# A change to a kernel

A Trainium2 kernel in raw Bass. Each change is traced through the code before it is run; then its result is given, and at the end why.

## The inputs

From the reference program:

~~~python
D_MODEL = 1024
BATCH = 1
SEQ = 512
DEPTH = 1
CHUNK = 64
Q_BLOCK = 128
N_MEM = 256
EPS = 1e-6
SB_HD = 128
SB_HEADS = D_MODEL // SB_HD
SB_W = SB_HEADS * SB_HD
ML_HEADS = 4
ML_HD = D_MODEL // ML_HEADS
ML_W = ML_HEADS * ML_HD
X_HEADS = 4
X_HD = D_MODEL // X_HEADS
X_W = X_HEADS * X_HD
CONV_W = 4
D_FF = 4 * D_MODEL
N_BRANCH = 3
IN_SIZES = (SB_W, SB_W, SB_W, ML_W, ML_W, ML_W, ML_W, ML_HEADS, ML_HEADS, X_W, N_BRANCH * D_MODEL)
IN_SPLITS = tuple(int(v) for v in np.cumsum(IN_SIZES)[:-1])
N_IN = int(sum(IN_SIZES))
GRID_W = 64
CTX_LEN = 256
N_BRANCH_2 = 4
MIX_WIDTH = D_MODEL // N_BRANCH_2
POOL_WINDOWS = (2, 4, 8, 16)
POOL_GROUPS = len(POOL_WINDOWS)
FNET_GROUPS = 4
HYENA_ORDER = 2
HYENA_BANDS = 16
HYENA_POS_DIM = 1 + 2 * HYENA_BANDS
HYENA_FILTER_HIDDEN = 64
HYENA_DECAY_TARGET = 1e-2
HYENA_FAST_DECAY = 0.3
HYENA_SLOW_DECAY = 1.5
HYENA_DECAY_SHIFT = 0.05
SHORT_CONV = 3
NA_HEAD_DIM = 64
NA_HEADS = MIX_WIDTH // NA_HEAD_DIM
NA_WIN_H = 8
def setup_inputs(seed=0):
    out = dict(first_inputs(seed))
    for name, value in second_inputs(seed + 1).items():
        if name != "x":
            out[name + "_2"] = value
    return out
def setup_inputs(seed=0):
    import zlib
    import numpy as np
    out = dict(_drawn_inputs(seed))
    spreads = {}
    factors = {'g_mix': 4.226,
     'b_gate': 8.0,
     'conv_b': 64.0,
     'ml_norm_g': 8.0,
     'g_mem': 8.0,
     'q_norm_g': 8.0,
     'k_norm_g': 8.0,
     'g_mlp': 3.335,
     'ctx_2': 6.533,
     'c_ctx_2': 3.08,
     'b_mod_2': 8.0,
     'norm1_g_2': 8.0,
     'norm2_g_2': 40.668,
     'pool_scale_2': 59.437,
     'hyena_conv_b_2': 29.659,
     'hyena_filt_w1_2': 6.187,
     'hyena_filt_b1_2': 8.0,
     'hyena_filt_w2_2': 5.972,
     'hyena_filt_b2_2': 8.0,
     'hyena_filt_w3_2': 5.218,
     'hyena_filt_b3_2': 39.774,
     'hyena_freq_2': 8.0,
     'na_rpb_2': 200.0,
     'ffn_conv_b_2': 200.0,
     'final_norm_g_2': 25.722}
    for name, (base, spread) in spreads.items():
        noise = np.random.default_rng([zlib.crc32(name.encode()), seed]).standard_normal(out[name].shape)
        drawn = base * np.exp(spread * noise) if base else spread * noise
        out[name] = jnp.asarray(drawn.astype(out[name].dtype))
    for name, factor in factors.items():
        out[name] = (out[name] * factor).astype(out[name].dtype)
    return out
~~~

## The kernel

This version passes the check below. Parts that the changes do not touch are left out, as marked.

~~~python
from contextlib import ExitStack
import numpy as np
import concourse.bass as bass
from concourse import mybir
F32 = mybir.dt.float32
F32R = mybir.dt.float32r
ALU = mybir.AluOpType
ACT = mybir.ActivationFunctionType
AX = mybir.AxisListType.X
P = 128
D = 1024
KT = D // P
S = 512
TT = S // P
M = 256
MT = M // P
EPS = 1e-6
SB_HEADS, SB_HD = 8, 128
ML_HEADS, ML_HD = 4, 256
X_HEADS, X_HD = 4, 256
FF_TILES = 4 * D // P
MIX = 256
GATES2 = 4
NA_HEADS, NA_HD = 4, 64
GRID = 64
# ... lines 26 to 30 left out
SLOTS = 4
# ... lines 32 to 37 left out
COL_AT, NCOLS = {}, 0
for _name, _n in COLS:
    COL_AT[_name] = NCOLS
# ... lines 41 to 72 left out
        self.prog, self.n, self.chunks = prog, n, chunks
        self.bodies, self.per, self.base, self.marks, self.heads = {}, {}, {}, {}, {}
class Engine:
    def __init__(self, prog, sem):
        self.prog, self.steps, self.counter = prog, [], Counter(sem)
    def do(self, emit, *waits, counter=None):
# ... lines 79 to 81 left out
        for w in waits:
# ... lines 83 to 86 left out
        if loop:
            waits = [w for w in waits if isinstance(w, Last) or w.loop is loop]
        def step(e, j):
            newest = {}
            for w in waits:
# ... lines 92 to 115 left out
        self.loop, self.marks, self.chunk = None, {}, 0
# ... lines 117 to 124 left out
    def mark(self, name, event):
        (self.loop.marks if self.loop else self.marks)[name] = event
        return event
    def last(self, name):
        if self.loop is None:
            return Last(self.marks.get(name))
        if name in self.loop.marks:
            return Last(self.loop.marks[name])
        return Last(self.marks.get(name), pending=self.loop, name=name)
# ... lines 134 to 137 left out
        first = self.chunk
        describe()
        assert self.chunk == first + chunks and chunks % SLOTS == 0
        self.chunk = first + chunks * n
# ... lines 142 to 145 left out
        for engine, body in loop.bodies.items():
# ... lines 147 to 161 left out
class Machine:
    def __init__(self, nc, total_chunks, stream):
        self.nc, self.prog, self.total, self.stream, self.loaded = nc, Program(), total_chunks, stream, 0
# ... lines 165 to 167 left out
        self.raw_in = [Counter(sem(f"raw_in{s}"), 16) for s in range(SLOTS)]
        self.hi_split, self.lo_split, self.used = (Counter(sem(n)) for n in ("hi_split", "lo_split", "chunk_used"))
        self.base = -(-nc.sbuf_base // 32) * 32 if isinstance(nc.sbuf_base, int) else 16896
        at = self.place
        self.raw = [at(f"raw{s}", 4 * s, [P, CHUNK]) for s in range(SLOTS)]
        self.whi = [at(f"whi{s}", 16 + 4 * s, [P, CHUNK], F32R) for s in range(SLOTS)]
        self.wlo = [at(f"wlo{s}", 32 + 4 * s, [P, CHUNK], F32R) for s in range(SLOTS)]
        self.bank = [nc.alloc_psum_tensor(f"bank{b}", [P, 512], F32) for b in range(8)]
    def place(self, name, kib, shape, dtype=F32):
        return self.nc.alloc_sbuf_tensor_at(name, shape, dtype, offset=self.base + int(kib * 1024))
# ... lines 178 to 182 left out
        raw = Event(self.raw_in[slot], 16 * (c // SLOTS + 1), loop, 16 * loop.chunks // SLOTS if loop else None)
        self.act.do(lambda e, j: e.activation(self.whi[slot][:], self.raw[slot][:], ACT.Copy),
                    raw, self.chunk_event(self.used, c - SLOTS), counter=self.hi_split)
    def take(self, matmuls, *waits):
        c, slot = self.prog.chunk, self.prog.chunk % SLOTS
        self.prog.chunk += 1
        if self.prog.loop or c + LEAD < self.total:
            self.split_high(c + LEAD)
        return self.pe.do(lambda e, j: matmuls(e, j, self.whi[slot], self.wlo[slot]),
                          self.chunk_event(self.lo_split, c), *waits, counter=self.used)
# ... lines 193 to 202 left out
    def load_chunks(self, upto):
        first, upto = self.loaded, min(upto, self.total)
        while self.loaded < min(SLOTS, upto) or (self.loaded < upto and self.loaded % SLOTS):
            c, s = self.loaded, self.loaded % SLOTS
            def one(e, _, c=c, s=s):
                if c >= SLOTS:
                    e.wait_ge(self.lo_split.sem, c - SLOTS + 1)
                e.dma_start(self.raw[s][:], self.stream[c]).then_inc(self.raw_in[s].sem, 16)
# ... lines 211 to 213 left out
        if rounds > 0:
            def many(e, _, first=self.loaded, rounds=rounds):
                with e.Fori(0, rounds) as j:
                    for s in range(SLOTS):
                        e.wait_ge(self.lo_split.sem, j * SLOTS + (first - SLOTS + s + 1))
                        e.dma_start(self.raw[s][:], self.stream[j * SLOTS + (first + s)]).then_inc(self.raw_in[s].sem, 16)
            self.sp.steps.append(many)
            self.loaded += rounds * SLOTS
        while self.loaded < upto:
            c, s = self.loaded, self.loaded % SLOTS
            def one(e, _, c=c, s=s):
                e.wait_ge(self.lo_split.sem, c - SLOTS + 1)
                e.dma_start(self.raw[s][:], self.stream[c]).then_inc(self.raw_in[s].sem, 16)
            self.sp.steps.append(one)
            self.loaded += 1
    def fetch(self, name, dst, src, *waits):
        self.load_chunks(self.prog.chunk + SLOTS)
        return self.sp.do(lambda e, j: e.dma_start(dst, src), *waits, counter=Counter(self.nc.alloc_semaphore(name), 16))
    def bank_free(self, b):
        return self.prog.last(f"bank{b} free")
    def free_bank(self, b, event):
        self.prog.mark(f"bank{b} free", event)
    def product_tile(self, b, hi, lo, *waits, kts=KT, cols=S, at=0, n=None):
        def mm(e, j, whi, wlo):
            out = self.bank[b][:, 0:cols]
            for k in range(kts):
                w = slice(k * P, (k + 1) * P)
                e.matmul(out, whi[:, w], hi[:, k, 0:cols], start=(k == 0), stop=False)
                e.matmul(out, whi[:, w], lo[:, k, 0:cols], start=False, stop=False)
                i = e.matmul(out, wlo[:, w], hi[:, k, 0:cols], start=False, stop=(k == kts - 1))
            return i
        return self.take(mm, self.bank_free(b), *waits)
    def product_rows(self, banks, hi, lo, k0, nk, width, total_k, *waits):
        def mm(e, j, whi, wlo):
            for t, b in enumerate(banks):
                tok = slice(t * P, (t + 1) * P)
                out = self.bank[b][:, 0:width]
                for n in range(nk):
                    k, w = k0 + n, slice(n * width, (n + 1) * width)
                    e.matmul(out, hi[:, k, tok], whi[:, w], start=(k == 0), stop=False)
                    e.matmul(out, lo[:, k, tok], whi[:, w], start=False, stop=False)
                    i = e.matmul(out, hi[:, k, tok], wlo[:, w], start=False, stop=(k == total_k - 1))
            return i
        if k0 == 0:
            waits = (*waits, *(self.bank_free(b) for b in banks))
        return self.take(mm, *waits)
    def split(self, hi, lo, src, *waits):
        a = self.act.do(lambda e, j: e.activation(hi(j), src(j), ACT.Copy), *waits)
        return self.dve.do(lambda e, j: e.tensor_tensor(lo(j), src(j), hi(j).bitcast(F32), ALU.subtract), a)
def program(nc, t):
# ... lines 264 to 266 left out
    prog, last, mark, place, bank = m.prog, m.prog.last, m.prog.mark, m.place, m.bank
    consts = place("consts", 48, [P, len(CONSTS), P])
    cols = place("cols", 53.5, [P, NCOLS])
    small = place("small", 55, [P, 256])
    C = {n: consts[:, i, :] for i, n in enumerate(CONSTS)}
    ident, ones = C["ident"], C["ones"]
    epsc = small[:, 255:256]
    def col(name, i=0):
# ... lines 275 to 282 stand in the diff
    got_x = m.fetch("in_x", x0[:], t["xT"])
    m.start_stream()
    eps_set = dve.do(lambda e, j: e.memset(epsc, EPS))
    def norm(src, n, hi, lo, gain, shift, sq, r, *ready):
# ... lines 287 to 297 left out
        for k in range(KT):
# ... lines 299 to 304 left out
            if shift is not None:
# ... lines 306 to 311 stand in the diff
        return Event(act.counter, act.counter.n)
    def pe_now():
        return Event(pe.counter, pe.counter.n)
    def used_now():
        return Event(m.used, m.used.n)
    sq = [place(f"sqa{i}", 120 + 2 * i, [P, S]) for i in range(2)]
    norm(x0, S, hhi, hlo, lambda k: col("g_mix", k), None, sq, place("ra", 124, [P, S]), got_x)
    h_ready = dve_now()
# ... lines 320 to 322 left out
    yhi, ylo = place("sb_yhi", 104, [P, KT, S], F32R), place("sb_ylo", 120, [P, KT, S], F32R)
# ... lines 324 to 327 left out
    def tiles_to(dst, scale, hi, lo, base=0, cols_=S, count=SLOTS):
        for u in range(count):
            b = prog.chunk % 4
            w = m.product_tile(b, hi, lo, h_ready, cols=cols_)
            ev = act.do(lambda e, j, u=u, b=b: e.activation(dst[:, j * SLOTS + (u + base), 0:cols_], bank[b][:, 0:cols_], ACT.Copy, scale=scale), w)
            m.free_bank(b, ev)
# ... lines 334 to 337 left out
        for tt in range(toks):
# ... lines 339 to 341 left out
    prog.loop_of(2, SLOTS, lambda: tiles_to(k_, 1.0, hhi, hlo))
    prog.loop_of(2, SLOTS, lambda: rows_to(hhi, hlo, 512, TT, lambda tt, ps, w: act.do(
# ... lines 344 to 349 stand in the diff
        return slice(CUT[c], CUT[c + 1])
    def diag(c):
        return slice(CUT[c], CUT[c] + P)
    def sb_head():
        ks = dve.do(lambda e, j: e.tensor_copy(kst[:], k_[:, j, :]), sb_in, last("sb kst read"))
        vs = dve.do(lambda e, j: e.tensor_copy(vst[:], v[:, :, bass.ds(j * P, P)]), sb_in, last("sb vst read"))
        for c in range(TT):
# ... lines 357 to 362 stand in the diff
        a = act.do(lambda e, j: e.activation(tmp[:], tmp[:], ACT.Ln, bias=1.0), a)
# ... lines 364 to 369 left out
        for c in range(TT):
# ... lines 371 to 377 left out
            r = pe.do(sums, s2)
# ... lines 379 to 392 stand in the diff
                b = prog.chunk % 4
                w = m.product_tile(b, hhi, hlo, h_ready)
                g = act.do(lambda e, j, b=b, half=half: e.activation(sig[half][:], bank[b][:], ACT.Sigmoid, bias=bias(j * 2 + half)),
                           w, last(f"sig{half} read"))
# ... lines 397 to 435 stand in the diff
            w = m.product_tile(b, hhi, hlo, h_ready)
# ... lines 437 to 444 left out
            a = act.do(lambda e, j, p=p: e.activation(csig[:], acc[p][:], ACT.Sigmoid), x, last("csig read"))
# ... lines 446 to 489 stand in the diff
    rden = small[:, 52:56]
    def ml_head():
# ... lines 492 to 495 left out
        for c in range(TT):
            def scores(e, j, c=c):
                for k in range(2):
                    i = e.matmul(bank[4 + c][:, 0:S - P * c], kst2[:, k, c * P:(c + 1) * P], mq[:, j * 2 + k, c * P:S],
                                 start=(k == 0), stop=(k == 1))
# ... lines 501 to 506 stand in the diff
            a = act.do(lambda e, j, c=c: e.activation(wgt[:, diag(c)], dg[:, c, :], ACT.Exp, bias=small[:, bass.ds(j + c * 4, 1)]),
                       d, ac, last("wgt read"))
            if c < TT - 1:
                a = act.do(lambda e, j, c=c: e.activation(wgt[:, CUT[c] + P:CUT[c + 1]], bank[3][:, (c + 1) * P:S], ACT.Exp,
                                                          bias=small[:, bass.ds(j + c * 4, 1)]))
# ... lines 512 to 517 left out
        for i in range(TT):
            def sums(e, j, i=i):
                for c in range(i + 1):
                    at = CUT[c] + (i - c) * P
# ... lines 522 to 538 stand in the diff
    def ml_out():
        for i in range(TT):
            x = dve.do(lambda e, j, i=i: e.tensor_scalar(hst[:, i, :], hm[:, j, i, :], small[:, bass.ds(j + (32 + i * 4), 1)], None, ALU.mult),
                       rms, last("hst turned"))
        for c in range(2):
# ... lines 544 to 549 left out
                                                                ALU.mult, ALU.mult), tr, v_read, last(f"row{c} read"))
            m.free_bank(4 + c, y)
# ... lines 552 to 558 stand in the diff
    xk = place("x_k", 128, [P, KT, M])
    xv = place("x_v", 136, [P, MT, D])
    xq = place("x_q", 144, [P, KT, S])
    xhi, xlo = place("x_yhi", 144, [P, KT, S], F32R), place("x_ylo", 160, [P, KT, S], F32R)
    xsq = place("x_sq", 176, [P, 2, S])
    xqst = place("x_qst", 180, [P, 2, S])
    xvst = place("x_vst", 184, [P, MT, X_HD])
    xp = place("x_p", 186, [P, TT, M])
    xpt = place("x_pt", 190, [P, MT, S])
    xr = place("x_r", 194, [P, S])
# ... lines 569 to 572 left out
    def mem_tiles(dst, hi, lo, ready, scale=None):
# ... lines 574 to 578 left out
    def mem_rows():
        for k0 in range(0, KT, 2):
            w = m.product_rows([0, 1], memhi, memlo, k0, 2, 512, KT, mem_ready)
# ... lines 582 to 595 stand in the diff
            return i
        s_ = pe.do(over_head, a, m.bank_free(4))
        a = act.do(lambda e, j: e.activation(xr[:, 0:M], bank[4][:, 0:M], ACT.Sqrt, bias=epsc, scale=1.0 / X_HD), s_, last("xr read"))
        m.free_bank(4, a)
        x = dve.do(lambda e, j: e.reciprocal(xr[:, 0:M], xr[:, 0:M]), a)
        for k in range(2):
# ... lines 602 to 608 stand in the diff
                    i = e.matmul(bank[5][:, tt:tt + 1], xsq[:, k, tt * P:(tt + 1) * P], ones[:, 0:1], start=(k == 0), stop=(k == 1))
            return i
# ... lines 611 to 617 stand in the diff
        qs = dve.do(lambda e, j: e.tensor_copy(xqst[:], xq[:, bass.ds(j * 2, 2), :]), rq_set, last("xqst read"))
        vs = dve.do(lambda e, j: e.tensor_copy(xvst[:], xv[:, :, bass.ds(j * X_HD, X_HD)]), last("xvst read"))
        for tt in range(TT):
# ... lines 621 to 623 left out
                return i
# ... lines 625 to 630 stand in the diff
            a = act.do(lambda e, j, tt=tt: e.activation(xp[:, tt, :], bank[4 + tt][:, 0:M], ACT.Exp, bias=nb[:, tt:tt + 1],
                                                        scale=small[:, bass.ds(j * 4 + (68 + tt), 1)], accum_out=rsum[:, tt:tt + 1]), x, last("xp read"))
# ... lines 633 to 635 left out
        for tt in range(TT):
            x2 = dve.do(lambda e, j, tt=tt: e.tensor_scalar(xp[:, tt, :], xp[:, tt, :], rinv[:, tt:tt + 1], None, ALU.mult), x)
        for mt in range(MT):
# ... lines 639 to 642 left out
            tr = pe.do(turn, x2, m.bank_free(4 + mt))
# ... lines 644 to 649 stand in the diff
                    i = e.matmul(bank[6 + c][:], xvst[:, mt, c * P:(c + 1) * P], xpt[:, mt, :], start=(mt == 0), stop=(mt == MT - 1))
                return i
            y = pe.do(out, a, vs, m.bank_free(6 + c))
# ... lines 653 to 660 stand in the diff
        def body():
            m.split(lambda j: hi[:, j, :], lambda j: lo[:, j, :], lambda j: src[:, j, :], *waits)
# ... lines 663 to 666 left out
    def add_tiles(hi, lo, ready, *waits):
        for u in range(SLOTS):
            b = prog.chunk % 4
            w = m.product_tile(b, hi, lo, ready)
            m.free_bank(b, dve.do(lambda e, j, u=u, b=b: e.tensor_tensor(resid[:, j * SLOTS + u, :], bank[b][:], resid[:, j * SLOTS + u, :], ALU.add),
                                  w, *waits))
# ... lines 673 to 676 left out
    h_ready = dve_now()
# ... lines 678 to 690 left out
    def down(hi, lo, nk, ready, finish):
        for n in range(nk // 2):
            def mm(e, j, whi, wlo, n=n):
                for o in range(4):
                    for kk in range(2):
                        k, w = 2 * n + kk, slice((kk * 4 + o) * P, (kk * 4 + o + 1) * P)
                        e.matmul(bank[o][:], whi[:, w], hi[:, k, :], start=(k == 0), stop=False)
                        e.matmul(bank[o][:], whi[:, w], lo[:, k, :], start=False, stop=False)
                        i = e.matmul(bank[o][:], wlo[:, w], hi[:, k, :], start=False, stop=(k == nk - 1))
                return i
# ... lines 701 to 703 left out
    for half in range(2):
        free = used_now()
        prog.loop_of(HALF // SLOTS, SLOTS, lambda: up_tiles(h_ready, free))
        u_ready = dve_now()
# ... lines 708 to 735 stand in the diff
    SH1, SC1, G1, SH2, SC2, G2 = range(0, 48, 8)
    for at, which, gain, scale in ((0, 0, "norm1_g", SC1), (8, 1, "norm1_g", SC1), (16, 0, "norm2_g", SC2)):
# ... lines 738 to 754 left out
    def sine(dst, ps, bias, *waits):
        f = cols[0:64, COL_AT["freq"]:COL_AT["freq"] + 1]
        x = dve.do(lambda e, j: e.tensor_scalar(fa[:], ps, bias, f, ALU.add, ALU.mult), *waits)
# ... lines 758 to 769 left out
    for tt in range(TT):
        for half in range(2):
# ... lines 772 to 779 left out
        for half in range(2):
# ... lines 781 to 795 left out
    for tt in range(TT):
# ... lines 797 to 805 left out
            def mm(e, j, whi, wlo, n=n):
                for f in range(2):
                    for k in range(TT):
                        w = slice((f * TT + k) * P, (f * TT + k + 1) * P)
                        e.matmul(bank[2 * n + f][:], whi[:, w], hi[:, k, :], start=(k == 0), stop=False)
                        e.matmul(bank[2 * n + f][:], whi[:, w], lo[:, k, :], start=False, stop=False)
                        i = e.matmul(bank[2 * n + f][:], wlo[:, w], hi[:, k, :], start=False, stop=(k == TT - 1))
                return i
# ... lines 814 to 832 left out
        m.free_bank(b, act.do(lambda e, j, i=i, b=b: e.activation(kctx[:, i, :], bank[b][:, 0:M], ACT.Copy), w))
    for k0 in (0, 4):
        w = m.product_rows([0, 1], chi, clo, k0, 4, MIX, KT, ctx_ready)
    for tt in range(MT):
        m.free_bank(tt, act.do(lambda e, j, tt=tt: e.activation(vctx[:, tt, :], bank[tt][:, 0:MIX], ACT.Copy), w))
# ... lines 838 to 840 left out
    h_ready = dve_now()
# ... lines 842 to 848 left out
        m.free_bank(b, act.do(lambda e, j, i=i, b=b: e.activation(pj[:, i, :], bank[b][:], ACT.Copy), w))
    for k0 in (0, 4):
        w = m.product_rows([0, 1, 2, 3], hhi, hlo, k0, 4, MIX, KT, h_ready)
    for tt in range(TT):
        m.free_bank(tt, act.do(lambda e, j, tt=tt: e.activation(nv[:, tt, :], bank[tt][:, 0:MIX], ACT.Copy), w))
# ... lines 854 to 893 left out
    for tt in range(TT):
# ... lines 895 to 899 left out
    def positions(sets, ready):
        for s, parts in enumerate(sets):
            for n in range(2):
                def mm(e, j, whi, wlo, s=s, n=n, parts=parts):
                    for i in range(2):
                        for kk in range(2):
                            w = slice(kk * 512, (kk + 1) * 512)
                            vhi, vlo = parts(2 * n + kk, i)
                            e.matmul(bank[i][:], vhi, whi[:, w], start=(s == 0 and n == 0 and kk == 0), stop=False)
                            e.matmul(bank[i][:], vlo, whi[:, w], start=False, stop=False)
                            ins = e.matmul(bank[i][:], vhi, wlo[:, w], start=False, stop=(s == 1 and n == 1 and kk == 1))
                    return ins
# ... lines 912 to 920 left out
        m.free_bank(i, m.split(lambda j, i=i: yhi2[:, 2 + i, :], lambda j, i=i: ylo2[:, 2 + i, :], lambda j, i=i: bank[i][:], w))
    fnet_done = used_now()
    hpad = place("hy_pad", 203, [P, S + 2])
    zh, zl = place("hy_zh", 154, [P, TT, MIX], F32R), place("hy_zl", 158, [P, TT, MIX], F32R)
    zc, zs = place("hy_zc", 104, [P, TT, MIX]), place("hy_zs", 108, [P, TT, MIX])
    t1, t2 = place("hy_t1", 176, [P, TT, MIX]), place("hy_t2", 192, [P, TT, MIX])
    ych, ycl = place("hy_ych", 154, [P, TT, MIX], F32R), place("hy_ycl", 158, [P, TT, MIX], F32R)
    ysh, ysl = place("hy_ysh", 203, [P, TT, MIX], F32R), place("hy_ysl", 172, [P, TT, MIX], F32R)
    x = dve.do(lambda e, j: e.memset(hpad[:, 0:1], 0.0), pj_done)
    x = dve.do(lambda e, j: e.memset(hpad[:, S + 1:S + 2], 0.0), pj_done)
    for i in range(6):
        a = act.do(lambda e, j, i=i: e.activation(hpad[:, 1:S + 1], pj[:, HY + i, :], ACT.Copy), x)
# ... lines 933 to 936 left out
    for order in range(2):
# ... lines 938 to 946 left out
        for s, dst in enumerate((zc, zs)):
            for n in range(2):
                def mm(e, j, whi, wlo, n=n):
                    for f in range(2):
                        for k in range(TT):
                            w = slice((f * TT + k) * P, (f * TT + k + 1) * P)
                            out = bank[2 * n + f][:, 0:MIX]
                            e.matmul(out, whi[:, w], zh[:, k, :], start=(k == 0), stop=False)
                            e.matmul(out, whi[:, w], zl[:, k, :], start=False, stop=False)
                            ins = e.matmul(out, wlo[:, w], zh[:, k, :], start=False, stop=(k == TT - 1))
                    return ins
# ... lines 958 to 980 left out
    NE = 2 * ROWS - 2
    bias = place("na_bias", 138, [P, NA_HEADS, NE * GRID])
# ... lines 983 to 1032 left out
    y_ready = dve_now()
# ... lines 1034 to 1043 left out
            def mm(e, j, whi, wlo):
                for b in range(GATES2):
                    for k in range(2):
                        wt = slice((2 * b + k) * P, (2 * b + k + 1) * P)
                        e.matmul(bank[4 + b][:], whi[:, wt], yhi2[:, 2 * b + k, :], start=(k == 0), stop=False)
                        e.matmul(bank[4 + b][:], whi[:, wt], ylo2[:, 2 * b + k, :], start=False, stop=False)
                        ins = e.matmul(bank[4 + b][:], wlo[:, wt], yhi2[:, 2 * b + k, :], start=False, stop=(k == 1))
                return ins
# ... lines 1052 to 1063 left out
    def gated_add(gate, store_at=None):
# ... lines 1065 to 1075 left out
    h_ready = dve_now()
# ... lines 1077 to 1106 left out
    for half in range(2):
        down(fhi, flo, FFN_TILES, f_ready, lambda o, w, half=half: gated_add(G2)(o, lambda j: half * 4 + o, w))
# ... lines 1109 to 1125 left out
def stream_plan():
    plan = []
    full = list(range(KT))
    def tiles(w, first, n, ks=full):
        for i in range(n):
            plan.append((w, ks, first + i * P, P))
    def rows(w, first, width, n, k_tiles=KT):
# ... lines 1133 to 1136 left out
    def gated(gate_first, proj):
        for i in range(KT):
            tiles("w_in", gate_first + i * P, 1)
            tiles(proj, i * P, 1)
    sbq, sbk, sbv, mq, mk, mv, mo = (i * D for i in range(7))
    mi = 7 * D
    xq = mi + 2 * ML_HEADS
    gate = xq + D
# ... lines 1145 to 1162 stand in the diff
        for g in range(2):
# ... lines 1164 to 1170 stand in the diff
    k_at = MIX * 6
# ... lines 1172 to 1198 left out
    before = (r[:, None] < r[None, :])
# ... lines 1200 to 1252 left out
    w_i, w_f = np.zeros((D, P), f), np.zeros((D, P), f)
# ... lines 1254 to 1261 left out
    for dst, (name, ks, first, width) in zip(stream, plan):
# ... lines 1263 to 1272 left out
        at = 64 * (g % 2)
# ... lines 1274 to 1290 left out
~~~

## The check

Each version is built for the chip and then run in the instruction-level simulator with its race detector on. The run must end, and the outputs must be finite and agree with the reference within bounds. A version can fail by a data race, a semaphore race, a deadlock, NaN or inf, wrong values, a read of memory that it has not written, or a refusal by the build. The simulator fills memory that was never written with NaN and refuses most reads of bytes that still belong to an earlier tile.

## Change 1, to the kernel above

~~~diff
--- before.py
+++ after.py
@@ -275,8 +275,10 @@
         return cols[:, COL_AT[name] + i:COL_AT[name] + i + 1]
     hhi, hlo = place("hhi", 56, [P, KT, S], F32R), place("hlo", 72, [P, KT, S], F32R)
     resid = place("resid", 88, [P, KT, S])
-    sig = [place(f"sig{i}", 200 + 2 * i, [P, S]) for i in range(2)]
-    prod = place("prod", 204, [P, S])
+    sig = [place(f"sig{i}", 184.5 + 2 * i, [P, S]) for i in range(2)]
+    prod = place("prod", 188.5, [P, S])
+    crhs = place("crhs", 206.5, [P, KT, 4], F32R)
+    mod = place("mod", 206.625, [P, 48, 2])
     got_consts = m.fetch("in_consts", consts[:], t["consts"])
     got_cols = m.fetch("in_cols", cols[:], t["cols"])
     x0 = place("x0", 104, [P, KT, S])
@@ -306,6 +308,24 @@
                 v = dve.do(lambda e, j, k=k, q=q: e.tensor_scalar(q[:, 0:n], q[:, 0:n], shift(k), None, ALU.add), v)
             mark(f"sq{k % 2} read", m.split(lambda j, k=k: hi[:, k, 0:n], lambda j, k=k: lo[:, k, 0:n],
                                             lambda j, q=q: q[:, 0:n], v))
+    cin = cols[:, COL_AT["c"]:COL_AT["c"] + 16].rearrange("p (w k) -> p k w", w=2)
+    cact, csg = (small[:, i:i + 16].rearrange("p (k w) -> p k w", w=2) for i in (184, 200))
+    a = act.do(lambda e, j: e.activation(csg, cin, ACT.Sigmoid), got_cols)
+    x = dve.do(lambda e, j: e.tensor_tensor(cact, csg, cin, ALU.mult), a)
+    a = act.do(lambda e, j: e.activation(crhs[:, :, 0:2], cact, ACT.Copy), x)
+    c_ready = dve.do(lambda e, j: e.tensor_tensor(crhs[:, :, 2:4], cact, crhs[:, :, 0:2].bitcast(F32), ALU.subtract), a)
+    def mod_chunk(b, at):
+        def mm(e, j, whi, wlo):
+            for k in range(KT):
+                w = slice(k * P, (k + 1) * P)
+                e.matmul(bank[b][:, 0:4], whi[:, w], crhs[:, k, :], start=(k == 0), stop=False, skip_group_check=True)
+                i = e.matmul(bank[b][:, 0:2], wlo[:, w], crhs[:, k, 0:2], start=False, stop=(k == KT - 1), skip_group_check=True)
+            return i
+        w = m.take(mm, m.bank_free(b), c_ready)
+        m.free_bank(b, dve.do(lambda e, j: e.tensor_reduce(mod[:, at(j), :], bank[b][:, 0:4].rearrange("p (s w) -> p w s", s=2), AX, ALU.add), w))
+    def raw_tile(b, dst, *waits):
+        w = m.product_tile(b, hhi, hlo, h_ready)
+        m.free_bank(b, act.do(lambda e, j: e.activation(dst(j), bank[b][:], ACT.Copy), w, *waits))
     def dve_now():
         return Event(dve.counter, dve.counter.n)
     def act_now():
@@ -344,6 +364,7 @@
         lambda e, j: e.activation(v[:, tt, bass.ds(j * 512, 512)], ps, ACT.Copy), w)))
     sb_in = act_now()
     CUT = [0, 512, 896, 1152, 1280]
+    mo = place("ml_o", 190.5, [P, KT, S])
     kst = place("sb_kst", 172, [P, S])
     vst = place("sb_vst", 174, [P, TT, P])
     def span(c):
@@ -357,6 +378,8 @@
             z = pe.do(lambda e, j, c=c: e.matmul(bank[4 + c][:, 0:S - P * c], kst[:, c * P:(c + 1) * P], q[:, j, c * P:S],
                                                  start=True, stop=False, skip_group_check=True), ks, m.bank_free(4 + c))
         mark("sb kst read", z)
+        raw_tile(0, lambda j: resid[:, j, :])
+        mod_chunk(2, lambda j: j * 2)
         for c in range(TT):
             a = act.do(lambda e, j, c=c: e.activation(tmp[:, span(c)], bank[4 + c][:, 0:S - P * c], ACT.Abs), z, last("sb tmp read"))
         a = act.do(lambda e, j: e.activation(tmp[:], tmp[:], ACT.Exp, scale=-1.0), a)
@@ -379,14 +402,33 @@
             x = act.do(lambda e, j, c=c: e.activation(att[:, span(c)], bank[4 + c][:, 0:S - P * c], ACT.Exp), r, last("sb att read"))
             m.free_bank(4 + c, x)
         mark("sb spl read", r)
+        raw_tile(1, lambda j: mo[:, j, :])
+        mod_chunk(2, lambda j: j * 2 + 1)
         for c in range(TT):
             y = pe.do(lambda e, j, c=c: e.matmul(bank[3][:, c * P:S], vst[:, c, :], att[:, span(c)], start=(c == 0), stop=(c == TT - 1),
                                                  skip_group_check=True), x, vs, m.bank_free(3))
         mark("sb vst read", y)
         mark("sb att read", y)
         m.free_bank(3, m.split(lambda j: yhi[:, j, :], lambda j: ylo[:, j, :], lambda j: bank[3][:], y))
-    prog.loop_of(SB_HEADS, 0, sb_head)
-    def gated_projection(branch, bhi, blo, bias, kts=KT, scale_of=None):
+    prog.loop_of(SB_HEADS, SLOTS, sb_head)
+    def stored_gates(first, raw, bhi, blo, bias):
+        y_ready, raw_in = dve_now(), act_now()
+        def body():
+            for u in range(SLOTS):
+                b, half = prog.chunk % 4, u % 2
+                g = act.do(lambda e, j, u=u, half=half: e.activation(sig[half][:], raw[:, j * SLOTS + u, :], ACT.Sigmoid, bias=bias(j * SLOTS + u)),
+                           raw_in, y_ready, last(f"sig{half} read"))
+                w = m.product_tile(b, bhi, blo, y_ready)
+                if first:
+                    x = dve.do(lambda e, j, b=b, u=u, half=half: e.tensor_tensor(resid[:, j * SLOTS + u, :], bank[b][:], sig[half][:], ALU.mult), w, g)
+                    m.free_bank(b, x)
+                else:
+                    x = dve.do(lambda e, j, b=b, half=half: e.tensor_tensor(prod[:], bank[b][:], sig[half][:], ALU.mult), w, g, last("prod read"))
+                    m.free_bank(b, x)
+                    mark("prod read", dve.do(lambda e, j, u=u: e.tensor_tensor(resid[:, j * SLOTS + u, :], resid[:, j * SLOTS + u, :], prod[:], ALU.add), x))
+                mark(f"sig{half} read", x)
+        prog.loop_of(2, SLOTS, body)
+    def gated_projection(bhi, blo, bias):
         y_ready = dve_now()
         def body():
             for half in range(2):
@@ -397,39 +439,61 @@
                 m.free_bank(b, g)
                 b = prog.chunk % 4
                 w = m.product_tile(b, bhi, blo, y_ready)
-                if branch == 0:
-                    x = dve.do(lambda e, j, b=b, half=half: e.tensor_tensor(resid[:, j * 2 + half, :], bank[b][:], sig[half][:], ALU.mult), w, g)
-                    m.free_bank(b, x)
-                else:
-                    x = dve.do(lambda e, j, b=b, half=half: e.tensor_tensor(prod[:], bank[b][:], sig[half][:], ALU.mult), w, g, last("prod read"))
-                    m.free_bank(b, x)
-                    mark("prod read", dve.do(lambda e, j, half=half: e.tensor_tensor(resid[:, j * 2 + half, :], resid[:, j * 2 + half, :], prod[:], ALU.add), x))
+                x = dve.do(lambda e, j, b=b, half=half: e.tensor_tensor(prod[:], bank[b][:], sig[half][:], ALU.mult), w, g, last("prod read"))
+                m.free_bank(b, x)
+                mark("prod read", dve.do(lambda e, j, half=half: e.tensor_tensor(resid[:, j * 2 + half, :], resid[:, j * 2 + half, :], prod[:], ALU.add), x))
                 mark(f"sig{half} read", x)
         prog.loop_of(KT // 2, SLOTS, body)
     def colj(name, i):
         return cols[:, bass.ds(i + COL_AT[name], 1)]
-    gated_projection(0, yhi, ylo, lambda i: colj("b_gate", i))
+    stored_gates(True, resid, yhi, ylo, lambda i: colj("b_gate", i))
     sb_done = used_now()
     mq = place("ml_q", 104, [P, KT, S])
     mk = place("ml_k", 120, [P, KT, S])
     hm = place("ml_hm", 120, [P, ML_HEADS, TT, ML_HD])
     mv = place("ml_v", 136, [P, TT, ML_HEADS, ML_HD + 1])
-    mo = place("ml_o", 152.25, [P, KT, S])
-    wgt = place("ml_w", 168.5, [P, 1280])
-    pmat = place("ml_p", 173.5, [P, 1280])
-    kst2 = place("ml_kst", 178.5, [P, 2, S])
-    rows = [place(f"ml_row{i}", 182.5 + 2 * i, [P, S]) for i in range(4)]
-    pad = [place(f"ml_pad{i}", 182.5 + 2.25 * i, [P, S + 3]) for i in range(2)]
-    acc = [place(f"ml_acc{i}", 187 + 2 * i, [P, S]) for i in range(2)]
-    csig = place("ml_csig", 191, [P, S])
-    selst = place("ml_sel", 193, [P, P])
-    dg = place("ml_dg", 193.5, [P, TT, P])
-    hst = place("ml_hst", 195.5, [P, TT, ML_HD])
-    sqs = place("ml_sqs", 199.5, [P, 128])
+    wgt = place("ml_w", 152.25, [P, 1280])
+    pmat = place("ml_p", 157.25, [P, 1280])
+    kst2 = place("ml_kst", 162.25, [P, 2, S])
+    rows = [place(f"ml_row{i}", 166.25 + 2 * i, [P, S]) for i in range(4)]
+    pad = [place(f"ml_pad{i}", 152.25 + 2.25 * i, [P, S + 3]) for i in range(2)]
+    acc = [place(f"ml_acc{i}", 156.75 + 2 * i, [P, S]) for i in range(2)]
+    csig = place("ml_csig", 160.75, [P, S])
+    selst = place("ml_sel", 176.75, [P, P])
+    dg = place("ml_dg", 177.25, [P, TT, P])
+    hst = place("ml_hst", 179.25, [P, TT, ML_HD])
     mhi, mlo = place("ml_yhi", 104, [P, KT, S], F32R), place("ml_ylo", 136, [P, KT, S], F32R)
     for i in range(2):
         zero = dve.do(lambda e, j, i=i: e.memset(pad[i][:, 0:3], 0.0), sb_done)
     onescol = dve.do(lambda e, j: e.memset(mv[:, :, :, ML_HD:ML_HD + 1], 1.0), sb_done)
+    bi = prog.chunk % 4
+    wi = m.product_tile(bi, hhi, hlo, h_ready)
+    bf = prog.chunk % 4
+    wf = m.product_tile(bf, hhi, hlo, h_ready)
+    r_i, r_f, r_t, r_a = rows
+    f1 = act.do(lambda e, j: e.activation(r_f[:], bank[bf][:], ACT.Identity, bias=col("b_f")), wf, sb_done)
+    i1 = act.do(lambda e, j: e.activation(r_i[:], bank[bi][:], ACT.Identity, bias=col("b_i")), wi, sb_done)
+    m.free_bank(bi, i1)
+    m.free_bank(bf, f1)
+    a = act.do(lambda e, j: e.activation(r_t[:], r_f[:], ACT.Abs), f1, i1)
+    a = act.do(lambda e, j: e.activation(r_t[:], r_t[:], ACT.Exp, scale=-1.0), a)
+    a = act.do(lambda e, j: e.activation(r_t[:], r_t[:], ACT.Ln, bias=1.0), a)
+    x = dve.do(lambda e, j: e.scalar_tensor_tensor(r_f[:], r_f[:], 0.0, r_t[:], ALU.min, ALU.subtract), a)
+    x1 = dve.do(lambda e, j: e.memset(r_a[:], 1.0), sb_done)
+    x = dve.do(lambda e, j: e.tensor_tensor_scan(r_t[:], r_a[:], r_f[:], 0.0, ALU.mult, ALU.add), x, x1)
+    x = dve.do(lambda e, j: e.tensor_tensor(r_i[:], r_i[:], r_t[:], ALU.subtract), x)
+    x = dve.do(lambda e, j: e.tensor_tensor_scan(r_f[:], r_a[:], r_i[:], 0.0, ALU.mult, ALU.max), x)
+    x = dve.do(lambda e, j: e.tensor_tensor(r_t[:], r_t[:], r_f[:], ALU.add), x)
+    acol = small[:, 0:16].rearrange("p (t h) -> p t h", t=TT)
+    gcol = small[:, 16:32].rearrange("p (t h) -> p t h", t=TT)
+    for tt in range(TT):
+        ta = pe.do(lambda e, j, tt=tt: e.transpose(bank[4][:, tt * P:(tt + 1) * P], r_i[:, tt * P:(tt + 1) * P], ident), x, m.bank_free(4))
+        tg = pe.do(lambda e, j, tt=tt: e.transpose(bank[5][:, tt * P:(tt + 1) * P], r_t[:, tt * P:(tt + 1) * P], ident), x, m.bank_free(5))
+    ac = act.do(lambda e, j: e.activation(acol, bank[4][:].rearrange("p (t c) -> p t c", t=TT)[:, :, 0:ML_HEADS], ACT.Copy), tg)
+    m.free_bank(4, ac)
+    gc = act.do(lambda e, j: e.activation(gcol, bank[5][:].rearrange("p (t c) -> p t c", t=TT)[:, :, 0:ML_HEADS], ACT.Exp, scale=-1.0), tg)
+    m.free_bank(5, gc)
+    rows_in = act_now()
     def conv_tiles(dst, first):
         for u in range(SLOTS):
             b, p = prog.chunk % 4, u % 2
@@ -446,44 +510,15 @@
             x = dve.do(lambda e, j, u=u, p=p: e.tensor_tensor(dst[:, j * SLOTS + u, :], acc[p][:], csig[:], ALU.mult), a, sb_done)
             mark(f"acc{p} read", x)
             mark("csig read", x)
-    prog.loop_of(2, SLOTS, lambda: conv_tiles(mq, 0))
+    def with_out_gates():
+        conv_tiles(mq, 0)
+        for u in range(SLOTS):
+            act.do(lambda e, j, u=u: e.activation(mo[:, j * SLOTS + u, :], mo[:, j * SLOTS + u, :], ACT.Sigmoid), act_now())
+    prog.loop_of(2, SLOTS, with_out_gates)
     prog.loop_of(2, SLOTS, lambda: conv_tiles(mk, 8))
     conv_done = dve_now()
     prog.loop_of(2, SLOTS, lambda: rows_to(hhi, hlo, 512, TT, lambda tt, ps, w: act.do(
         lambda e, j: e.activation(mv[:, tt, bass.ds(j * 2, 2), 0:ML_HD], ps.rearrange("p (h d) -> p h d", h=2), ACT.Copy), w, sb_done)))
-    def out_gate_tiles():
-        for u in range(SLOTS):
-            b = prog.chunk % 4
-            w = m.product_tile(b, hhi, hlo, h_ready)
-            m.free_bank(b, act.do(lambda e, j, u=u, b=b: e.activation(mo[:, j * SLOTS + u, :], bank[b][:], ACT.Sigmoid), w, sb_done))
-    prog.loop_of(2, SLOTS, out_gate_tiles)
-    bi = prog.chunk % 4
-    wi = m.product_tile(bi, hhi, hlo, h_ready)
-    bf = prog.chunk % 4
-    wf = m.product_tile(bf, hhi, hlo, h_ready)
-    r_i, r_f, r_t, r_a = rows
-    f1 = act.do(lambda e, j: e.activation(r_f[:], bank[bf][:], ACT.Identity, bias=col("b_f")), wf, conv_done)
-    i1 = act.do(lambda e, j: e.activation(r_i[:], bank[bi][:], ACT.Identity, bias=col("b_i")), wi, conv_done)
-    m.free_bank(bi, i1)
-    m.free_bank(bf, f1)
-    a = act.do(lambda e, j: e.activation(r_t[:], r_f[:], ACT.Abs), f1, i1)
-    a = act.do(lambda e, j: e.activation(r_t[:], r_t[:], ACT.Exp, scale=-1.0), a)
-    a = act.do(lambda e, j: e.activation(r_t[:], r_t[:], ACT.Ln, bias=1.0), a)
-    x = dve.do(lambda e, j: e.scalar_tensor_tensor(r_f[:], r_f[:], 0.0, r_t[:], ALU.min, ALU.subtract), a)
-    x1 = dve.do(lambda e, j: e.memset(r_a[:], 1.0), conv_done)
-    x = dve.do(lambda e, j: e.tensor_tensor_scan(r_t[:], r_a[:], r_f[:], 0.0, ALU.mult, ALU.add), x, x1)
-    x = dve.do(lambda e, j: e.tensor_tensor(r_i[:], r_i[:], r_t[:], ALU.subtract), x)
-    x = dve.do(lambda e, j: e.tensor_tensor_scan(r_f[:], r_a[:], r_i[:], 0.0, ALU.mult, ALU.max), x)
-    x = dve.do(lambda e, j: e.tensor_tensor(r_t[:], r_t[:], r_f[:], ALU.add), x)
-    acol = small[:, 0:16].rearrange("p (t h) -> p t h", t=TT)
-    gcol = small[:, 16:32].rearrange("p (t h) -> p t h", t=TT)
-    for tt in range(TT):
-        ta = pe.do(lambda e, j, tt=tt: e.transpose(bank[4][:, tt * P:(tt + 1) * P], r_i[:, tt * P:(tt + 1) * P], ident), x, m.bank_free(4))
-        tg = pe.do(lambda e, j, tt=tt: e.transpose(bank[5][:, tt * P:(tt + 1) * P], r_t[:, tt * P:(tt + 1) * P], ident), x, m.bank_free(5))
-    ac = act.do(lambda e, j: e.activation(acol, bank[4][:].rearrange("p (t c) -> p t c", t=TT)[:, :, 0:ML_HEADS], ACT.Copy), tg)
-    m.free_bank(4, ac)
-    gc = act.do(lambda e, j: e.activation(gcol, bank[5][:].rearrange("p (t c) -> p t c", t=TT)[:, :, 0:ML_HEADS], ACT.Exp, scale=-1.0), tg)
-    m.free_bank(5, gc)
     ml_in = act_now()
     ssq = small[:, 32:48]
     den = small[:, 48:52]
@@ -501,6 +536,8 @@
                 return i
             sc = pe.do(scores, ks, m.bank_free(4 + c))
         mark("ml kst read", sc)
+        for u in range(2):
+            mod_chunk(u, lambda j, u=u: j * 4 + (16 + u))
         for c in range(TT):
             d = dve.do(lambda e, j, c=c: e.tensor_tensor(dg[:, c, :], bank[3][:, c * P:(c + 1) * P], C["hide_after"], ALU.add), mx, last("dg read"))
         for c in range(TT):
@@ -522,17 +559,20 @@
                     ins = e.matmul(bank[4 + i][:, 0:ML_HD + 1], pmat[:, at:at + P], mv[:, c, j, :], start=(c == 0), stop=(c == i))
                 return ins
             n = pe.do(sums, x, onescol)
+            if i == 1:
+                mod_chunk(2, lambda j: j * 4 + 18)
             d = act.do(lambda e, j, i=i: e.activation(den[:, i:i + 1], bank[4 + i][:, ML_HD:ML_HD + 1], ACT.Abs), n, last("den read"))
             d = dve.do(lambda e, j, i=i: e.tensor_scalar(den[:, i:i + 1], den[:, i:i + 1], small[:, bass.ds(j + (16 + i * 4), 1)], None, ALU.max), d, gc)
             d = dve.do(lambda e, j, i=i: e.reciprocal(rden[:, i:i + 1], den[:, i:i + 1]), d, last("rden read"))
             a = act.do(lambda e, j, i=i: e.activation(hm[:, j, i, :], bank[4 + i][:, 0:ML_HD], ACT.Copy, scale=rden[:, i:i + 1]), d, ks)
             m.free_bank(4 + i, a)
             a2 = act.do(lambda e, j, i=i: e.activation(hst[:, i, :], hm[:, j, i, :], ACT.Square, accum_out=small[:, bass.ds(j + (32 + i * 4), 1)]), a, last("hst read"))
+        mod_chunk(0, lambda j: j * 4 + 19)
         mark("rden read", a)
         mark("den read", d)
         mark("hst read", a2)
         mark("pmat read", n)
-    prog.loop_of(ML_HEADS, 0, ml_head)
+    prog.loop_of(ML_HEADS, SLOTS, ml_head)
     a = act.do(lambda e, j: e.activation(ssq, ssq, ACT.Sqrt, bias=epsc, scale=1.0 / ML_HD), act_now())
     rms = dve.do(lambda e, j: e.reciprocal(ssq, ssq), a)
     v_read = pe_now()
@@ -552,7 +592,7 @@
             mark(f"row{c} read", m.split(lambda j, c=c: mhi[:, j * 2 + c, :], lambda j, c=c: mlo[:, j * 2 + c, :], lambda j, c=c: rows[c][:], y))
         mark("hst turned", tr)
     prog.loop_of(ML_HEADS, 0, ml_out)
-    gated_projection(1, mhi, mlo, lambda i: colj("b_gate", i + 8))
+    gated_projection(mhi, mlo, lambda i: colj("b_gate", i + 8))
     ml_done = used_now()
     mem = place("x_mem", 104, [P, KT, M])
     memhi, memlo = place("x_memhi", 112, [P, KT, M], F32R), place("x_memlo", 120, [P, KT, M], F32R)
@@ -582,14 +622,20 @@
         for tt in range(MT):
             m.free_bank(tt, act.do(lambda e, j, tt=tt: e.activation(xv[:, tt, bass.ds(j * 512, 512)], bank[tt][:], ACT.Copy), w, ml_done))
     prog.loop_of(2, SLOTS, mem_rows)
-    prog.loop_of(2, SLOTS, lambda: tiles_to(xq, 1.0, hhi, hlo))
-    xq_done = act_now()
+    xk_done = act_now()
+    mem_done = used_now()
+    xgate = place("x_gate", 104, [P, KT, S])
     gqk = small[:, 64:66]
     x = dve.do(lambda e, j: e.tensor_tensor(gqk, cols[:, COL_AT["q_norm_g"]:COL_AT["q_norm_g"] + 2],
                                             cols[:, COL_AT["k_norm_g"]:COL_AT["k_norm_g"] + 2], ALU.mult))
     gqk_set = dve.do(lambda e, j: e.tensor_scalar(gqk, gqk, X_HD ** -0.5, None, ALU.mult), x)
     def x_norms():
-        a = act.do(lambda e, j: e.activation(xsq[:, :, 0:M], xk[:, bass.ds(j * 2, 2), :], ACT.Square), xq_done, last("xsq read"))
+        for k in range(2):
+            raw_tile(k, lambda j, k=k: xq[:, j * 2 + k, :], ml_done)
+        xq_in = act_now()
+        for k in range(2):
+            raw_tile(2 + k, lambda j, k=k: xgate[:, j * 2 + k, :], mem_done)
+        a = act.do(lambda e, j: e.activation(xsq[:, :, 0:M], xk[:, bass.ds(j * 2, 2), :], ACT.Square), xk_done, last("xsq read"))
         def over_head(e, j):
             for k in range(2):
                 i = e.matmul(bank[4][:, 0:M], ones, xsq[:, k, 0:M], start=(k == 0), stop=(k == 1))
@@ -602,7 +648,7 @@
             x = dve.do(lambda e, j, k=k: e.scalar_tensor_tensor(xk[:, j * 2 + k, :], xk[:, j * 2 + k, :], gqk[:, k:k + 1], xr[:, 0:M],
                                                                 ALU.mult, ALU.mult), x, gqk_set)
         mark("xr read", x)
-        a = act.do(lambda e, j: e.activation(xsq[:], xq[:, bass.ds(j * 2, 2), :], ACT.Square), s_)
+        a = act.do(lambda e, j: e.activation(xsq[:], xq[:, bass.ds(j * 2, 2), :], ACT.Square), s_, xq_in)
         def columns(e, j):
             for tt in range(TT):
                 for k in range(2):
@@ -611,7 +657,7 @@
         c = pe.do(columns, a, m.bank_free(5))
         mark("xsq read", c)
         m.free_bank(5, act.do(lambda e, j: e.activation(small[:, bass.ds(j * 4 + 68, 4)], bank[5][:, 0:TT], ACT.Sqrt, bias=epsc, scale=1.0 / X_HD), c))
-    prog.loop_of(X_HEADS, 0, x_norms)
+    prog.loop_of(X_HEADS, SLOTS, x_norms)
     rq_set = dve.do(lambda e, j: e.reciprocal(small[:, 68:84], small[:, 68:84]), act_now())
     mxs, nb, rsum, rinv = small[:, 84:88], small[:, 88:92], small[:, 92:96], small[:, 96:100]
     def x_head():
@@ -625,6 +671,8 @@
             lg = pe.do(logits, qs, m.bank_free(4 + tt))
             x = dve.do(lambda e, j, tt=tt: e.tensor_reduce(mxs[:, tt:tt + 1], bank[4 + tt][:, 0:M], AX, ALU.max), lg, last("mxs read"))
         mark("xqst read", lg)
+        for u in range(2):
+            mod_chunk(u, lambda j, u=u: j * 4 + (32 + u))
         x = dve.do(lambda e, j: e.scalar_tensor_tensor(nb, mxs, -1.0, small[:, bass.ds(j * 4 + 68, 4)], ALU.mult, ALU.mult), x, last("nb read"))
         mark("mxs read", x)
         for tt in range(TT):
@@ -644,6 +692,8 @@
             a = act.do(lambda e, j, mt=mt: e.activation(xpt[:, mt, :], bank[4 + mt][:], ACT.Copy), tr, last("xpt read"))
             m.free_bank(4 + mt, a)
         mark("xp read", tr)
+        for u in range(2, 4):
+            mod_chunk(u % 3, lambda j, u=u: j * 4 + (32 + u))
         for c in range(2):
             def out(e, j, c=c):
                 for mt in range(MT):
@@ -653,8 +703,8 @@
             m.free_bank(6 + c, m.split(lambda j, c=c: xhi[:, j * 2 + c, :], lambda j, c=c: xlo[:, j * 2 + c, :], lambda j, c=c: bank[6 + c][:], y))
         mark("xpt read", y)
         mark("xvst read", y)
-    prog.loop_of(X_HEADS, 0, x_head)
-    gated_projection(2, xhi, xlo, lambda i: colj("b_gate", i + 16))
+    prog.loop_of(X_HEADS, SLOTS, x_head)
+    stored_gates(False, xgate, xhi, xlo, lambda i: colj("b_gate", i + 16))
     x_done = used_now()
     mixhi, mixlo = place("mixhi", 104, [P, KT, S], F32R), place("mixlo", 120, [P, KT, S], F32R)
     def split_all(hi, lo, src, n, *waits):
@@ -708,28 +758,7 @@
         prog.loop_of(2, HALF // 2, lambda: down(uhi, ulo, HALF, u_ready, lambda o, w: dve.do(
             lambda e, j: e.tensor_tensor(resid[:, j * 4 + o, :], bank[o][:], resid[:, j * 4 + o, :], ALU.add), w)))
     ff_done = used_now()
-    cact = place("cact", 104, [P, KT, 2])
-    csg = place("csg", 104.25, [P, KT, 2])
-    crhs = place("crhs", 104.5, [P, KT, 4], F32R)
-    mod = place("mod", 202.5, [P, 48, 2])
     gsc = small[:, 100:148]
-    cin = cols[:, COL_AT["c"]:COL_AT["c"] + 16].rearrange("p (w k) -> p k w", w=2)
-    a = act.do(lambda e, j: e.activation(csg[:], cin, ACT.Sigmoid), ff_done)
-    x = dve.do(lambda e, j: e.tensor_tensor(cact[:], csg[:], cin, ALU.mult), a)
-    a = act.do(lambda e, j: e.activation(crhs[:, :, 0:2], cact[:], ACT.Copy), x)
-    c_ready = dve.do(lambda e, j: e.tensor_tensor(crhs[:, :, 2:4], cact[:], crhs[:, :, 0:2].bitcast(F32), ALU.subtract), a)
-    def mod_tiles():
-        for u in range(SLOTS):
-            b = prog.chunk % 4
-            def mm(e, j, whi, wlo, b=b):
-                for k in range(KT):
-                    w = slice(k * P, (k + 1) * P)
-                    e.matmul(bank[b][:, 0:4], whi[:, w], crhs[:, k, :], start=(k == 0), stop=False, skip_group_check=True)
-                    i = e.matmul(bank[b][:, 0:2], wlo[:, w], crhs[:, k, 0:2], start=False, stop=(k == KT - 1), skip_group_check=True)
-                return i
-            w = m.take(mm, m.bank_free(b), c_ready)
-            m.free_bank(b, dve.do(lambda e, j, u=u, b=b: e.tensor_reduce(mod[:, j * SLOTS + u, :], bank[b][:, 0:4].rearrange("p (s w) -> p w s", s=2), AX, ALU.add), w))
-    prog.loop_of(48 // SLOTS, SLOTS, mod_tiles)
     x = dve_now()
     for w in range(2):
         x = dve.do(lambda e, j, w=w: e.tensor_tensor(mod[:, :, w], mod[:, :, w], cols[:, COL_AT["b_mod"]:COL_AT["b_mod"] + 48], ALU.add), x)
@@ -1145,18 +1174,26 @@
     tiles("w_in", sbq, 8)
     tiles("w_in", sbk, 8)
     rows("w_in", sbv, 512, 2)
-    gated(gate, "w_sb_proj")
+    for h in range(SB_HEADS):
+        tiles("w_in", gate + h * P, 1)
+        tiles("w_mod", 2 * h * P, 1)
+        tiles("w_in", mo + h * P, 1)
+        tiles("w_mod", (2 * h + 1) * P, 1)
+    tiles("w_sb_proj", 0, 8)
+    tiles("w_i", 0, 1)
+    tiles("w_f", 0, 1)
     tiles("w_in", mq, 8)
     tiles("w_in", mk, 8)
     rows("w_in", mv, 512, 2)
-    tiles("w_in", mo, 8)
-    tiles("w_i", 0, 1)
-    tiles("w_f", 0, 1)
+    tiles("w_mod", 16 * P, 16)
     gated(gate + D, "w_ml_proj")
     tiles("w_mem_kv", 0, 8)
     rows("w_mem_kv", D, 512, 2)
-    tiles("w_in", xq, 8)
-    gated(gate + 2 * D, "w_x_proj")
+    for h in range(X_HEADS):
+        tiles("w_in", xq + h * X_HD, 2)
+        tiles("w_in", gate + 2 * D + h * X_HD, 2)
+    tiles("w_mod", 32 * P, 16)
+    tiles("w_x_proj", 0, 8)
     tiles("w_out", 0, 8)
     for half in range(2):
         tiles("w_ff1", half * 2 * D, 16)
@@ -1164,7 +1201,6 @@
             for n in range(FF_TILES // 4):
                 k = half * (FF_TILES // 2) + 2 * n
                 plan.append(("w_ff2", [k, k + 1], g * 512, 512))
-    tiles("w_mod", 0, 48)
     for mat in ("cos0", "sin0"):
         for n in range(2):
             plan.append((mat, "pairs", 2 * n, P))
~~~

### Trace

1. The diff, hunk by hunk.
   - `sig` moves to 184.5, `prod` to 188.5. `crhs` is placed at 206.5 and `mod` at 206.625.
   - The `cact`/`csg`/`crhs` preparation moves to the front, with `cact` and `csg` in `small` 184:216. `mod_chunk` and `raw_tile` are new.
   - `mo` is placed at 190.5 before the sb loop.
   - `sb_head` gains four chunks, on banks 0, 2, 1, 2. Raw gates go into `resid` and `mo`.
   - `stored_gates` is new, and `gated_projection` loses its branch.
   - The ml buffers are repacked at 152.25 to 183.25, and `sqs` goes.
   - The i/f rows move ahead of the convolutions, and `mo` gets an in-place Sigmoid.
   - `ml_head` gains four mod chunks, on banks 0, 1, 2, 0.
   - `x_norms` makes `xq` and `xgate` (at 104). `x_head` gains four mod chunks, on banks 0, 1, 2, 0.
   - The late `cact`, `csg`, `crhs`, `mod` and `mod_tiles` go.
   - `stream_plan` is reordered.

2. Does the plan match the takes?
   - sb trip j takes gate j, mod 2j, mo j, mod 2j+1. The plan lists gate h, w_mod 2h, mo h, w_mod 2h+1, so trips 0, 4 and 7 give mod rows 0/1, 8/9, 14/15.
   - Next come w_sb_proj x8 (two trips of four), w_i, w_f, then mq, mk and mv, as in the code.
   - ml trip j writes rows 4j+16 to 4j+19, so j=3 ends at 31.
   - x_norms takes two xq and two gates per trip, and x_head writes 4j+32 to 4j+35, ending at 47.
   - All 48 rows are written once, in plan order.

3. Do chunk counts keep the four-slot rule? The sb loop has 4, ml 4, x_norms 4 and x_head 4 chunks per trip. The pair w_i, w_f is two chunks, so the following loops start at slot 2. The removed placement also put two single chunks before later loops, and `assert self.chunk == first + chunks and chunks % SLOTS == 0` constrains only the trip length. `prog.chunk % 4` is constant over trips of four, so banks stay fixed. This closes.

4. Banks.
   - In sb, bank 3 holds the output and banks 4 to 7 the scores. The new work uses 0, 1 and 2, and each take waits on `bank_free`.
   - `mod_chunk` opens with `start=(k == 0)` on columns 0:4, then adds wlo into 0:2. The bits of columns 0:4 are set by that first matmul, so both additions accumulate, as the Trainium skill's PSUM page describes.
   - The reduce gives (hi·hi + lo·hi) + hi·lo per column. PSUM is its only tensor input, which is legal for VectorE.

5. `crhs` takes 8*4*4 = 128 B, so 206.5 to 206.625. `mod` takes 48*2*4 = 384 B, so 206.625 to 207.0. With base 16896 the end is 16896 + 211968 = 228864 B, below 224 KiB = 229376 B. The space suffices for that base.

6. ml overlaps.
   - `wgt` is 152.25–157.25, `pmat` to 162.25, `kst2` to 166.25, `rows` to 174.25.
   - `selst` is 176.75–177.25, `dg` to 179.25, `hst` to 183.25. `sig` starts at 184.5.
   - `pad` ends at 156.75, `acc` at 160.75 and `csig` at 162.75.
   - `rows` starts at 166.25, so the i/f rows survive the convolutions. That was the reason for the old `conv_done` wait, and `sb_done` is enough here.
   - `mlo` spans 136–152 and `mo` sits alone at 190.5–206.5. These close.

7. x section. `x_r` is 194–196, on top of `mo`. Its first write follows matmuls behind the ml section, and `mo` has no reader after `ml_out`. `xgate` at 104–120 covers `mem` and `memhi`, and its writes wait for `mem_done`. `xsq` 176–180, `xqst` to 184, `xvst` 184–186 and `xp` to 190 cover `sig` and `prod` bytes. The sig/prod reads finish in `gated_projection`, and the VectorE work in `x_head` that feeds `xvst` and `xp` stands behind the wait on `rq_set`, a later VectorE instruction. `stored_gates` reuses `sig` after `x_head`, behind `y_ready`.

8. Is `act_now()` inside a loop sound? `with_out_gates` and `x_norms` call it while a loop is being described. It yields `Event(act.counter, act.counter.n)` with no loop, and of such events the body keeps only those with `w.loop is loop`.
   - If `n` advances during the description, a wait placed ahead of the loop would ask for an increment from inside it, which would hang.
   - If `n` stays at the loop's start, the wait is harmless. The Square in `x_norms` is then still ordered through `s_`, which waits on an ACT instruction issued after the xq copies (the Trainium skill states ScalarE is strict FIFO).
   - The lines defining `n` in a loop are left out, so this stays open.

9. Does `resid` hold something else during sb? The q, k_ and v placements are left out. `resid[:, j, :]` is first written in trip j, and nothing printed reads another tensor at 88–104. This stays open too.

10. Who else writes the bytes of `mod` after it is filled? It used to be 202.5–202.875. Now its contents must live from the sb loop until the second block's end. The printed later placements near there are:
    - `hpad = place("hy_pad", 203, [P, S + 2])`: 2056 B, ending at about 205.01, clear of `mod`.
    - `ysh, ysl = place("hy_ysh", 203, [P, TT, MIX], F32R), ...`: 4*256*4 = 4096 B, so 203 to 207.0.

    The second one covers 206.5–207.0. `mod` begins 3.625 KiB = 3712 B into it, element 928 = 3*256 + 160. So `ysh[:, 3, 160:256]` is exactly the 96 values of `mod`. The old 202.5–202.875 lay wholly below 203.

11. Is `mod` needed after the hyena section writes `ysh`? `b_mod` is added in place for all 48 rows, and the layout is `SH1, SC1, G1, SH2, SC2, G2 = range(0, 48, 8)`. After hyena and attention the code runs the output gating, a norm, and `gated_add(G2)` for `half` 0 and 1. `gsc` receives only scaled gains for SC1, SC1 and SC2 in the printed loop, at 0, 8 and 16. Nothing printed copies G1, SH2 or G2 out of `mod`. The body of `gated_add` is left out, but its index argument points into the `mod` layout. The G1, SH2 and G2 rows would then hold the high parts of a hyena spectrum, which are finite floats.

12. Would this show first as a race or an unwritten read? `ysh` comes long after the norm1 reads of `mod` and is produced from results behind VectorE work. The later `mod` reads follow VectorE work that depends on the hyena result. Both accesses are ordered and the bytes are written, so neither a race nor a NaN fill is expected. The damage lies in the values.

13. Weighing. The plan, banks and ml packing hold. The in-loop `act_now()` could hang, but only on an unseen counter rule. The overlap of `hy_ysh` (203–207) with `mod` (206.625–207) follows from printed numbers and happens on every schedule, replacing gates and shifts the second block still needs. The forecast is finite but wrong outputs, with a deadlock as the lesser possibility.

Verdict before the run: it gives wrong values (chance of passing: 6 in 100).

### Result

The version read memory that it had not written, or went out of bounds.

~~~text
RuntimeError: Attempt to read data for sbuf tensor mod_71 (id: 28) accessed memory that's potentially conflicting with
  - hy_ysh_190 (line 177, 
~~~

## Trying a fix

Step 10 found it: the message's mod_71 is the tile at 206.625 to 207.0, and hy_ysh_190 is the one at 203 to 207.0. The repair can hold the values elsewhere before ysh is written. Adding b_mod into a tile at the old 202.5 does so.

~~~diff
--- before.py
+++ after.py
@@ -279,5 +279,5 @@
     prod = place("prod", 188.5, [P, S])
     crhs = place("crhs", 206.5, [P, KT, 4], F32R)
-    mod = place("mod", 206.625, [P, 48, 2])
+    mod_in = place("mod_in", 206.625, [P, 48, 2])
     got_consts = m.fetch("in_consts", consts[:], t["consts"])
     got_cols = m.fetch("in_cols", cols[:], t["cols"])
@@ -323,5 +323,5 @@
             return i
         w = m.take(mm, m.bank_free(b), c_ready)
-        m.free_bank(b, dve.do(lambda e, j: e.tensor_reduce(mod[:, at(j), :], bank[b][:, 0:4].rearrange("p (s w) -> p w s", s=2), AX, ALU.add), w))
+        m.free_bank(b, dve.do(lambda e, j: e.tensor_reduce(mod_in[:, at(j), :], bank[b][:, 0:4].rearrange("p (s w) -> p w s", s=2), AX, ALU.add), w))
     def raw_tile(b, dst, *waits):
         w = m.product_tile(b, hhi, hlo, h_ready)
@@ -759,8 +759,9 @@
             lambda e, j: e.tensor_tensor(resid[:, j * 4 + o, :], bank[o][:], resid[:, j * 4 + o, :], ALU.add), w)))
     ff_done = used_now()
+    mod = place("mod", 202.5, [P, 48, 2])
     gsc = small[:, 100:148]
     x = dve_now()
     for w in range(2):
-        x = dve.do(lambda e, j, w=w: e.tensor_tensor(mod[:, :, w], mod[:, :, w], cols[:, COL_AT["b_mod"]:COL_AT["b_mod"] + 48], ALU.add), x)
+        x = dve.do(lambda e, j, w=w: e.tensor_tensor(mod[:, :, w], mod_in[:, :, w], cols[:, COL_AT["b_mod"]:COL_AT["b_mod"] + 48], ALU.add), x, ff_done, act_now())
     SH1, SC1, G1, SH2, SC2, G2 = range(0, 48, 8)
     for at, which, gain, scale in ((0, 0, "norm1_g", SC1), (8, 1, "norm1_g", SC1), (16, 0, "norm2_g", SC2)):
~~~

All 48 rows leave mod_in before hyena writes ysh, and mod then occupies 202.5 to 202.875, where it lived through the second block of the passing version. The waits on ff_done and act_now() keep its first write behind the first block's uses of those bytes. No total grows. The remaining risk is a second fault, hidden so far, such as a left-out second-block use of sig or prod at their new addresses. Chance of passing: 82 in 100.

The patched version passed the check.

The run confirms the cure: the check passes, though the patched version was not run on a chip. `mod_in` keeps its early fill, and the `b_mod` add copies it to 202.5. The patch gives up a single `mod` tile. The added waits on `ff_done` and `act_now()` were not tested apart, so their need is unproven. For base 16896, `mod` at 207.0 to 207.375 would also fit and clear `ysh`, untested, so holding the values elsewhere is not something the repair must do by a copy.

## Why change 1 failed

The deciding rule is the check's own, stated with it: most reads of bytes that still belong to another tile are refused. Before the change the table was filled only after `ff_done`, at an address that the hyena section's printed tiles leave alone. The reading instruction is not shown; it is likely a second-block gate or shift.

A chip has no tile ownership and would hand back spectrum values in place of modulation rows, so the outputs would be wrong there too (not run). That follows from the addresses and from the message, which reports a read of `mod` in conflict with `ysh`; the lines that use the modulation rows in the second block are left out.

The trace in hindsight. Steps 10 and 11 hold. Step 12 went wrong: "Both accesses are ordered and the bytes are written, so neither a race nor a NaN fill is expected. The damage lies in the values." It tested only for a race and for unwritten memory. The check's text also says the simulator "refuses most reads of bytes that still belong to an earlier tile". Two `place` names over one range, with a read through the name not written last, meets that for most reads before any output is compared. Step 13 and the verdict repeat the forecast of wrong values.

Step 8's possible hang did not occur: the patched version keeps the `act_now()` calls inside the loops and passes.

Step 7 was incomplete: `xpt` at 190 to 194 also covers the last 0.5 KiB of `prod`. It also lists `xsq` and `xqst` among the tiles over `sig` and `prod`, but both end by 184, below `sig` at 184.5.

Step 6 gives 156.75 as the end of `pad`. The second `pad` starts at 154.5 and takes 515*4 = 2060 B, so it ends at about 156.51; 156.75 is where `acc` starts. Its conclusion is not affected.

To carry over. When a change moves a buffer and lengthens its life, compare its byte range with every buffer written between its first write and last read, wherever that buffer is placed, including those in untouched lines. Where the checker tracks which tile owns bytes and the overwritten buffer is read again, forecast a refused read at the overlap, ahead of wrong values.
